# A change to a kernel

A Trainium2 kernel in Tile. Each change is traced through the code before it is run; then its result is given, and at the end why.

## The inputs

From the reference program:

~~~python
D_MODEL = 1024
BATCH = 1
SEQ = 512
DEPTH = 1
HEAD_DIM = 64
NSA_HEADS = 8
NSA_KV_GROUPS = 2
NSA_HPG = NSA_HEADS // NSA_KV_GROUPS
RWKV_HEADS = 8
D_NSA = NSA_HEADS * HEAD_DIM
D_RWKV = RWKV_HEADS * HEAD_DIM
D_MIX = D_NSA + D_RWKV
D_KV = NSA_KV_GROUPS * HEAD_DIM
CMP_BLOCK = 32
CMP_STRIDE = 16
CMP_HIDDEN = 128
SEL_BLOCK = 64
SEL_TOPN = 16
WINDOW = 512
Q_BLOCK = 128
N_BUCKETS = 32
MAX_DISTANCE = 128
LORA_W = 64
LORA_A = 64
LORA_G = 128
D_FF = 2816
CONV_W = 3
NORM_EPS = 1e-6
GN_EPS = 64e-5
NEG_INF = -1e30
FORCE_SCORE = 1e9
NSA_SPLITS = (D_NSA, D_KV, D_KV, D_KV, D_KV, D_KV, D_KV, 3 * NSA_HEADS)
RWKV_SPLITS = (D_RWKV, D_RWKV, D_RWKV, LORA_W, LORA_A, LORA_G)
D_NSA_IN = sum(NSA_SPLITS)
D_RWKV_IN = sum(RWKV_SPLITS)
D_IN = D_NSA_IN + D_RWKV_IN
kernel_name = 'hymba_nsa_rwkv7_convffn'
_first_inputs = setup_inputs
_narrow_inputs = setup_inputs
~~~

## The kernel

This version passes the check below. Parts that the changes do not touch are left out, as marked.

~~~python
# ... lines 1 to 5 stand in the diff
from concourse import mybir
from concourse._compat import with_exitstack
F32 = mybir.dt.float32
F32R = mybir.dt.float32r
AF = mybir.ActivationFunctionType
ALU = mybir.AluOpType
# ... lines 12 to 17 stand in the diff
for _n, _w in (("n1g", 8), ("n2g", 8), ("mu", 14), ("w0", 4), ("a0", 4), ("kk", 4), ("ka", 4), ("rk", 4),
               ("lnw", 4), ("lnb", 4), ("qg", 1), ("kg", 3), ("b1", 2), ("cb", 44), ("cw", 132)):
# ... lines 20 to 23 left out
_o = 0
for _n, _w in (("ident", 128), ("bones", 128), ("mask", 128), ("reset", 512), ("sel", 2), ("ones", 1), ("row", 1)):
# ... lines 26 to 37 stand in the diff
    def new(self, ap, tag):
        self.unborn[ap.tensor.name] = tag
# ... lines 40 to 63 left out
def hymba_kernel(ctx: ExitStack, tc: tile.TileContext, xT, wst, wf, wtA, wtB, wtC, fv, la, g2, relb, pos, cw1, cw2, cb2,
# ... lines 65 to 67 left out
    V, S, G, PE, SP = (_Eng(e, order) for e in (nc.vector, nc.scalar, nc.gpsimd, nc.tensor, nc.sync))
    if tap is None:
        tap = lambda name, ap: None
    P = ctx.enter_context(tc.tile_pool(name="P", bufs=1))
# ... lines 72 to 78 stand in the diff
        return T([128, 1024], dt, "H", name, NH)
    def t2(name, tag="t2"):
        return T([128, 528], F32, tag, name, {"t2": NT2, "zz": NZ, "t2g": NG}[tag])
    def zz(name):
        return t2(name, "zz")
    def sm(name, n, tag="sm"):
        return T([128, 64], F32, tag, name, NS if tag == "sm" else 4)[:, :n]
    def PS(tag):
        return order.new(ps.tile([128, 512], F32, tag=tag, name=tag, bufs=PSB[tag]), "ps_" + tag)
    def const(shape, dt, name):
        return P.tile(shape, dt, tag=name, name=name, bufs=1)
    def wunit(src, n):
        raw = T([128, 512], F32, "raw", "raw", NR)
        hi, lo = T([128, 512], F32R, "hi", "hi", NW), T([128, 512], F32R, "lo", "lo", NW)
        SP.dma_start(raw[:, :n], src)
        S.copy(out=hi[:, :n], in_=raw[:, :n])
        V.tensor_tensor(out=lo[:, :n], in0=raw[:, :n], in1=hi[:, :n].bitcast(F32), op=ALU.subtract)
        return hi, lo
    def wtiles(src, k0, k1):
        for k in range(k0, k1):
            if (k - k0) % 4 == 0:
                n = min(4, k1 - k)
                hi, lo = wunit(src[:, k * 128:(k + n) * 128], n * 128)
# ... lines 102 to 104 left out
        PE.matmul(out, wh, xh, start=first, stop=False)
        PE.matmul(out, wh, xl, start=False, stop=False)
        PE.matmul(out, wl, xh, start=False, stop=last)
    fvt = const([128, NFV], F32, "fvt")
    S.dma_start(fvt, fv)
    def fvc(name, i=0, rows=slice(0, 128)):
        o, w = FV[name]
        return fvt[rows, o + i:o + i + 1]
# ... lines 113 to 120 left out
    ident, ones, bones, sel, reset = ccs("ident"), ccs("ones"), ccs("bones"), ccs("sel"), ccs("reset")
    maskv = ccs("mask").rearrange("p (ar x) -> p ar x", ar=2)
    mhalf = const([128, 16], F32, "mhalf")
    G.memset(mhalf, -0.5)
    omm = const([128, 14], F32, "omm")
    V.tensor_scalar(out=omm, in0=fvs("mu"), scalar1=-1.0, scalar2=1.0, op0=ALU.mult, op1=ALU.add)
    hka, omka, hw0, ha0 = (const([128, 4], F32, n) for n in ("hka", "omka", "hw0", "ha0"))
    for dst, n in ((hka, "ka"), (hw0, "w0"), (ha0, "a0")):
        V.tensor_scalar(out=dst, in0=fvs(n), scalar1=0.5, scalar2=None, op0=ALU.mult)
    V.tensor_scalar(out=omka, in0=hka, scalar1=-1.0, scalar2=1.0, op0=ALU.mult, op1=ALU.add)
# ... lines 131 to 140 left out
    TH = const([128, 512], F32, "TH")
    SG = const([128, 512], F32, "SG")
    def bc(ap, shape):
        return ap.broadcast_to(shape)
    def rstd_bcast(ss_sb, rs, rsB, tag):
        pst = PS(tag)
        for tt in range(4):
            PE.matmul(pst[:, tt:tt + 1], ss_sb[:, tt * 128:(tt + 1) * 128], ones, start=True, stop=True)
        V.tensor_scalar(out=rs, in0=pst[:, 0:4], scalar1=1.0 / 1024, scalar2=1e-6, op0=ALU.mult, op1=ALU.add)
        G.tensor_tensor(out=rs, in0=rs, in1=mhalf[:, 0:4], op=ALU.pow)
        rbv = t2("rb")[:, 0:512].rearrange("p (a b) -> p a b", b=128)
        V.tensor_copy(rbv, bc(rs.rearrange("p (a b) -> p a b", b=1), [128, 4, 128]))
        psb = PS(tag)
        for tt in range(4):
# ... lines 155 to 161 stand in the diff
        if kt % 2 == 0:
            xh2, xl2 = H("XH", F32R), H("XL", F32R)
        c = slice(kt % 2 * 512, kt % 2 * 512 + 512)
# ... lines 165 to 168 left out
        S.activation(out=xh, in_=xr, func=AF.Identity, scale=fvc("n1g", kt))
        V.scalar_tensor_tensor(out=xl, in0=xr, scalar=fvc("n1g", kt), in1=xh.bitcast(F32), op0=ALU.mult,
                               op1=ALU.subtract)
        if kt == 0:
            S.activation(out=ssq, in_=xr, func=AF.Square)
        else:
            sq = t2("sq")[:, 0:512]
            S.activation(out=sq, in_=xr, func=AF.Square)
            G.tensor_tensor(out=ssq, in0=ssq, in1=sq, op=ALU.add)
        for half in range(2):
            hi, lo = wunit(wst[kt][:, half * 384:half * 384 + 384], 384)
            for i in range(3):
                w = slice(i * 128, i * 128 + 128)
# ... lines 182 to 196 stand in the diff
        zp = zz("zp")
        S.activation(out=zp[:, 0:512], in_=z[:, 0:512], func=AF.Copy, scale=fvc("mu", f))
        a, b = z[:, 1:513], zp[:, 0:512]
        if len(out.shape) == 3:
            a = a.rearrange("p (x y) -> p x y", y=out.shape[2])
            b = b.rearrange("p (x y) -> p x y", y=out.shape[2])
        V.scalar_tensor_tensor(out=out, in0=a, scalar=omm[:, f:f + 1], in1=b, op0=ALU.mult, op1=ALU.add)
    class J:
        pass
    JJ, GG = [J() for _ in range(4)], [J() for _ in range(2)]
    c16 = "p (c t) -> p c t"
    def krv(j):
# ... lines 209 to 222 stand in the diff
            gr.UV = [H("UV").rearrange("p (c j k) -> p c j k", c=4, j=2) for _ in range(2)]
            gr.At = H("At").rearrange("p (j a k) -> p j a k", j=2, a=4)
            gr.AV = H("AV").rearrange("p (a j k) -> p a j k", a=4, j=2)
            gr.Sb = H("Sb").rearrange("p (c j x) -> p c j x", c=4, j=2)
            gr.bv = H("bv").rearrange("p (j t) -> p j t", j=2)
        o.AR = H("AR").rearrange("p (c a t) -> p c a t", c=16, a=2)
        o.BKt = H("BKt").rearrange("p (c k) -> p c k", c=8)
        o.Ma = H("Ma").rearrange("p (h c x) -> p h c x", h=2, c=8)
# ... lines 231 to 236 stand in the diff
        S.activation(out=sgw, in_=pw, func=AF.Tanh, scale=0.5, bias=hw0[:, j:j + 1])
        V.tensor_scalar(out=sgw, in0=sgw, scalar1=0.5, scalar2=0.5, op0=ALU.mult, op1=ALU.add)
        pa = PS("rp")
        PE.matmul(pa, lat[64:128, j * 128:(j + 1) * 128], TH[64:128], start=True, stop=True)
        a = t2("a")[:, 0:512]
        S.activation(out=a, in_=pa, func=AF.Tanh, scale=0.5, bias=ha0[:, j:j + 1])
        V.tensor_tensor_scan(out=sgw, data0=reset, data1=sgw, initial=0.0, op0=ALU.mult, op1=ALU.add)
        W = t2("W")
        Wv = W.rearrange(c16, c=16)
        G.memset(Wv[:, :, 0:1], 1.0)
        S.activation(out=Wv[:, :, 1:33], in_=sgw.rearrange(c16, c=16), func=AF.Exp, scale=-DEC)
        iW = t2("iW")[:, 0:512]
# ... lines 249 to 265 stand in the diff
        kkn = t2("kkn")[:, 0:512]
        V.scalar_tensor_tensor(out=kkn, in0=K, scalar=fvc("kk", j), in1=pb, op0=ALU.mult, op1=ALU.mult)
        Af = t2("Af")[:, 0:512]
# ... lines 269 to 274 stand in the diff
                               op1=ALU.mult)
        S.activation(out=a, in_=a, func=AF.Identity, scale=hka[:, j:j + 1], bias=omka[:, j:j + 1])
# ... lines 277 to 307 stand in the diff
                for q in range(4):
                    cp = 4 * half + q
                    PE.matmul(pi[:, q * 128:(q + 1) * 128].rearrange("p (a c t) -> p a c t", a=2, c=2),
                              BK[rows, cp * 128:(cp + 1) * 128],
                              o.AR[rows, 2 * cp:2 * cp + 2].rearrange("p c a t -> p a c t"), start=True, stop=True)
                piv = pi.rearrange("p (q a x) -> p a q x", q=4, a=2)
# ... lines 314 to 319 stand in the diff
        Zd = dram.tile([2, 2, 16, 32, 32], F32, name=f"Zd{g}")
        Uh, Zh = H("U"), H("Z")
        for o in js:
            JJ[o].XT = H("XT").rearrange("p (h a x) -> p h a x", h=2, a=4)
# ... lines 324 to 330 left out
        for par in range(2):
            for c2 in range(2):
                p0 = 64 * par + 32 * c2
                SP.dma_start(Ub[p0:p0 + 32], Ld[c2].rearrange("s x t -> x s t"))
        for par in range(2):
            SP.dma_start(Zh[64 * par:64 * par + 64, 0:512], eye[:, par * 512:par * 512 + 512].broadcast_to([64, 512]))
        for j in js:
# ... lines 338 to 344 stand in the diff
                    for h2 in range(2):
# ... lines 346 to 351 stand in the diff
            V.tensor_tensor(out=tv, in0=bc(Zb[:, 0:r, jj:jj + 1], [128, r, n]),
                            in1=bc(Ub[:, jj:jj + 1, jj + 1:32], [128, r, n]), op=ALU.mult)
            V.tensor_tensor(out=Zb[:, 0:r, jj + 1:32], in0=Zb[:, 0:r, jj + 1:32], in1=tv, op=ALU.add)
        for par in range(2):
            SP.dma_start(Zd.rearrange("c j x (s e) t -> e (c j x) s t", e=2)[par], Zb[64 * par:64 * par + 64])
        for jj in range(2):
            o = JJ[js[jj]]
            xv = o.XT.rearrange("p h a x -> p (h a) x")
# ... lines 360 to 379 stand in the diff
        oo = [JJ[j] for j in js]
        gr.MRh, gr.MRl = (H(n, F32R).rearrange("p (j t) -> p j t", j=2) for n in ("MRh", "MRl"))
# ... lines 382 to 388 stand in the diff
            r2 = slice(64 * c2, 64 * c2 + 64)
            ru = slice(64 * c2, 64 * c2 + 32)
            cur, nxt = c % 4, (c + 1) % 4
            uv = gr.UV[cp // 4][:, cp % 4]
            if c:
                pu = PS("rw")
                for jj in range(2):
# ... lines 396 to 401 stand in the diff
                return
            sw = T([128, 128], F32, "sw", "sw", 2)
# ... lines 404 to 412 left out
            for h2 in range(2):
                rr = slice(64 * h2, 64 * h2 + 64)
                if c:
                    V.tensor_tensor(out=gr.Sb[rr, nxt, :, rr], in0=sw[rr, 0:128].rearrange(w2, j=2),
# ... lines 417 to 422 stand in the diff
                PE.matmul(py[64 * e:64 * e + 64, h * 64:(h + 1) * 64], oo[h // 2].Mr[:, h % 2, cp],
                          gr.UV[cp // 4][:, cp % 4, h // 2, (h % 2) * 64:(h % 2) * 64 + 64], start=(h == 0), stop=False,
                          skip_group_check=True)
            for c in (2 * cp, 2 * cp + 1):
                if c == 0:
                    continue
                r4 = slice(32 * (c % 4), 32 * (c % 4) + 32)
                for jj in range(2):
                    PE.matmul(py[r4, jj * 128:(jj + 1) * 128], oo[jj].AR[:, c, 1, :], gr.Sb[:, c % 4, jj],
                              start=False, stop=True, skip_group_check=True)
        def norm(py, tt):
            yv = py[:, 0:256].rearrange(h4, h=4)
            m8, v8 = sm("m8", 4, "smg"), sm("v8", 4, "smg")
            V.tensor_reduce(out=m8, in_=yv, axis=AX.X, op=ALU.add)
            V.tensor_scalar(out=m8, in0=m8, scalar1=-1.0 / 64, scalar2=None, op0=ALU.mult)
            yb = t2("yb", "t2g")
            yc, sq = yb[:, 0:256], yb[:, 256:512]
            for h in range(4):
                S.activation(out=sq[:, h * 64:(h + 1) * 64], in_=yv[:, h], func=AF.Square, bias=m8[:, h:h + 1],
                             accum_out=v8[:, h:h + 1])
            V.tensor_scalar(out=v8, in0=v8, scalar1=1.0 / 64, scalar2=64e-5, op0=ALU.mult, op1=ALU.add)
            G.tensor_tensor(out=v8, in0=v8, in1=mhalf[:, 0:4], op=ALU.pow)
# ... lines 445 to 451 stand in the diff
            for jj in range(2):
# ... lines 453 to 459 stand in the diff
            V.tensor_tensor(out=y1, in0=y1, in1=gr.bv[:, :, tsl], op=ALU.add)
# ... lines 461 to 475 stand in the diff
    S.dma_start(post, pos)
# ... lines 477 to 481 left out
    G.memset(zt, 0.0)
# ... lines 483 to 490 stand in the diff
        for g in range(2):
            rg = slice(64 * g, 64 * g + 64)
            S.copy(out=x2[0:64, g, 0:512], in_=kz[rg])
            V.tensor_copy(x2[64:128, g, 0:511], kz[rg, 1:512])
        xb = H("xb").rearrange("p (u g c) -> p u g c", u=16, g=2)
        G.memset(xb[:, :, :, 31:32], 0.0)
        for g in range(2):
            src = bass.AP(tensor=x2.tensor, offset=x2[:, g].offset, ap=[x2.ap[0], [2, 16], [16, 31]])
# ... lines 499 to 512 stand in the diff
        V.tensor_scalar(out=hu, in0=hu, scalar1=0.044715, scalar2=1.0, op0=ALU.mult, op1=ALU.add)
        V.tensor_tensor(out=hu, in0=hu, in1=hx, op=ALU.mult)
# ... lines 515 to 520 stand in the diff
        V.tensor_tensor(out=kc, in0=pc2[0:64, 0:64], in1=cb2t[:, kv * 64:kv * 64 + 64], op=ALU.add)
        if kv == 0:
            sq, ss = sm("sqc", 64)[0:64], sm("ssc", 1)[0:64]
            S.activation(out=sq, in_=kc, func=AF.Square, accum_out=ss)
            V.tensor_scalar(out=ss, in0=ss, scalar1=1.0 / 64, scalar2=1e-6, op0=ALU.mult, op1=ALU.add)
            G.tensor_tensor(out=ss, in0=ss, in1=mhalf[0:64, 0:1], op=ALU.pow)
# ... lines 527 to 532 stand in the diff
            V.scalar_tensor_tensor(out=K2c[:, 1], in0=pt[:, 0:64], scalar=fvc("kg", 0),
                                   in1=K2c[:, 0].bitcast(F32), op0=ALU.mult, op1=ALU.subtract)
        else:
            for g in range(2):
                for h4 in range(4):
                    S.copy(out=Vc[32 * h4:32 * h4 + 32, g, h4, 0:64], in_=kc[32 * g:32 * g + 32])
            for g in range(2):
                for h4 in range(4):
# ... lines 541 to 543 left out
                    V.tensor_tensor(out=Vc[ro, g, h4, 64:128], in0=vt[ro], in1=Vc[ro, g, h4, 0:64].bitcast(F32),
                                    op=ALU.subtract)
    ssq4 = const([128, 4, 12], F32, "ssq4")
    rq = const([128, 4, 12], F32, "rq")
# ... lines 548 to 556 stand in the diff
                tc_ = slice(tt * 128, tt * 128 + 128)
# ... lines 558 to 563 stand in the diff
            q = qs[tt // 2][:, tt % 2]
            sq = zz("sqn")
            if ci == 0:
                S.activation(out=q[:, 0:320], in_=p[:, 0:320], func=AF.Copy, scale=rs)
# ... lines 568 to 591 left out
    def nsa_norm():
        V.tensor_scalar(out=rq, in0=ssq4, scalar1=1.0 / 64, scalar2=1e-6, op0=ALU.mult, op1=ALU.add)
        for tt in range(4):
            G.tensor_tensor(out=rq[:, tt], in0=rq[:, tt], in1=mhalf[:, 0:12], op=ALU.pow)
        V.tensor_scalar(out=rq[:, :, 0:8], in0=rq[:, :, 0:8], scalar1=0.125, scalar2=None, op0=ALU.mult)
# ... lines 597 to 600 left out
    def posbias():
        for c0, m in ((0, 512), (512, 128)):
            o1 = zz("o1")[0:33, 0:m]
            SP.dma_start(o1, oh[:, c0:c0 + m])
            pbv = PS("mm")
            PE.matmul(pbv[0:8, 0:m], rbt, o1, start=True, stop=True)
            bs = zz("bs")[0:8, 0:m]
            V.tensor_copy(bs, pbv[0:8, 0:m])
            SP.dma_start(bvec[:, c0:c0 + m], bs)
        pbc = PS("mm")
        for half in range(2):
            o1 = zz("o1")[0:33, 0:512]
            SP.dma_start(o1, ohc[:, half * 512:half * 512 + 512])
            for i in range(4):
                PE.matmul(pbc[:, (4 * half + i) * 8:(4 * half + i) * 8 + 8], o1[:, i * 128:(i + 1) * 128], rbt,
                          start=True, stop=True)
        bs = sm("bsc", 64)
        V.tensor_copy(bs, pbc[:, 0:64])
        SP.dma_start(bcv.rearrange("i p h -> p i h"), bs.rearrange("p (i h) -> p i h", h=8))
    K2 = [[None, None], [None, None]]
    Q2 = [None] * 4
# ... lines 622 to 631 stand in the diff
                         identity=ident)
        k2_ = H("K2", F32R).rearrange("p (z s) -> p z s", z=2)
        K2[br][g] = k2_
# ... lines 635 to 647 stand in the diff
            pt = PS("rp")
            for a in range(2):
                for h in range(2):
                    PE.transpose(out=pt[:, (h * 2 + a) * 128:(h * 2 + a + 1) * 128],
                                 in_=qd[:, a, h].rearrange("p u d -> p (u d)"), identity=ident)
            ptv = pt.rearrange("p (h t) -> p h t", h=2)
            qo = q2_[:, :, th * 256:(th + 1) * 256]
# ... lines 655 to 660 stand in the diff
        G.memset(BC[:, :, 0], NEG)
        for qb in range(4):
            src = bass.AP(tensor=bcv.tensor, offset=bcv.offset + 64 * qb, ap=[[8, 8], [62 * 8, 16], [1, 248]])
            SP.dma_start(BC[:, qb, 1:32].rearrange("p c h -> p (c h)"), src)
        PcH, PcL = Pc[:] = [H(n, F32R).rearrange("p (g t) -> p g t", g=2) for n in ("PcH", "PcL")]
        for qb in range(4):
            qsl = slice(qb * 128, (qb + 1) * 128)
            pc = PS("mm")
# ... lines 669 to 673 left out
            L = zz("Lc")[:, 0:256]
# ... lines 675 to 683 left out
            V.tensor_tensor(out=z8, in0=z8, in1=gates[:, qb, :, 0], op=ALU.mult)
# ... lines 685 to 701 stand in the diff
                bt = H("bias")
                for h2 in range(2):
                    h = 4 * g + 2 * hp + h2
                    bias[h] = bt[:, h2 * 512:h2 * 512 + 512]
                    SP.dma_start(bias[h], bass.AP(tensor=bvec.tensor, offset=bvec.offset + 640 * h, ap=[[1, 128], [1, 512]]))
        st, Es = sm("st", 12), []
        for h4 in range(4):
            h = 4 * g + h4
            sc = PS("mm")
# ... lines 711 to 720 stand in the diff
        V.reciprocal(out=st[:, 0:4], in_=st[:, 8:12])
        V.tensor_tensor(out=st[:, 0:4], in0=st[:, 0:4], in1=gates[:, qb, 4 * g:4 * g + 4, 1 + br], op=ALU.mult)
# ... lines 723 to 740 stand in the diff
        of = zz("of")[:, 0:256].rearrange("p (a q) -> p a q", a=2)
        if qb == 0:
            MNh[g], MNl[g] = (H(n, F32R).rearrange("p (a t) -> p a t", a=2) for n in ("MNh", "MNl"))
        for h2 in range(2):
            a, b = (slice(0, 64), slice(64, 128)) if h2 == 0 else (slice(64, 128), slice(0, 64))
            S.copy(out=of[a], in_=otv[b, h2])
# ... lines 747 to 780 stand in the diff
        for n, t in (("MR", (GG[j // 2].MRh, GG[j // 2].MRl)), ("MN", (MNh[j // 2], MNl[j // 2]))):
            tap(f"{n}{j}h", t[0][:, j % 2])
            tap(f"{n}{j}l", t[1][:, j % 2])
    if upto < 5:
        return
# ... lines 786 to 797 stand in the diff
        SP.dma_start(xr, xT[:, m])
        V.tensor_tensor(out=x1[:, c], in0=p, in1=xr, op=ALU.add)
        S.activation(out=hh[:, c], in_=x1[:, c], func=AF.Identity, scale=fvc("n2g", m))
        V.scalar_tensor_tensor(out=hl[:, c], in0=x1[:, c], scalar=fvc("n2g", m), in1=hh[:, c].bitcast(F32),
                               op0=ALU.mult, op1=ALU.subtract)
        if m == 0:
            S.activation(out=ssq, in_=x1[:, c], func=AF.Square)
        else:
            sq = t2("sq2")[:, 0:512]
# ... lines 807 to 811 left out
    rstd_bcast(ssq, rstd2, rstdB, "py")
    acts = []
    for j in range(22):
# ... lines 815 to 821 stand in the diff
            G.memset(z[:, 0:2], 0.0)
            V.tensor_tensor(out=z[:, 2:514], in0=p, in1=rstdB, op=ALU.mult)
            u = t2("uf")[:, 0:512]
# ... lines 825 to 828 left out
        S.activation(out=us[1], in_=us[1], func=AF.Silu)
        V.tensor_tensor(out=us[0], in0=us[0], in1=us[1], op=ALU.mult)
        a = H("act", F32R)
        ah, al = a[:, 0:512], a[:, 512:1024]
        S.copy(out=ah, in_=us[0])
        V.tensor_tensor(out=al, in0=us[0], in1=ah.bitcast(F32), op=ALU.subtract)
        acts.append((ah, al))
# ... lines 836 to 842 stand in the diff
                mm3(pq[m], hi, lo, acts[k][0], acts[k][1], k == 0, k == 21)
            if k1 == 22:
                y = t2("y")[:, 0:512]
# ... lines 846 to 882 left out
    for ph in range(16):
# ... lines 884 to 888 left out
def _layout(I):
# ... lines 890 to 896 left out
    tiles = [w[:, r0 + 1536:r0 + 1664], w[:, r0 + 1664:r0 + 1792]]
# ... lines 898 to 925 left out
    pos = I["cmp_pos"][0].reshape(2, 16, 2, 64).transpose(2, 3, 0, 1).reshape(128, 32)
    cw1 = c(I["cmp_w1"][0].reshape(2, 16, 128, 128).transpose(0, 2, 1, 3)).reshape(2, 128, 2048)
# ... lines 928 to 933 left out
    K = _consts()
# ... lines 935 to 957 left out
~~~

## The check

Each version is built for the chip and then run in the instruction-level simulator with its race detector on. The run must end, and the outputs must be finite and agree with the reference within bounds. A version can fail by a data race, a semaphore race, a deadlock, NaN or inf, wrong values, a read of memory that it has not written, or a refusal by the build. The simulator fills memory that was never written with NaN and refuses most reads of bytes that still belong to an earlier tile. Tile gives a tile its slot at its first write; tiles of one tag take their slots in the order in which the code first writes them, while other ready work may be reordered; a deadlock over slots is found when the kernel is built.

## Change 1, to the kernel above

~~~diff
--- before.py
+++ after.py
@@ -1,5 +1,6 @@
 import math
 from contextlib import ExitStack
+from itertools import cycle
 import numpy as np
 import concourse.bass as bass
 import concourse.tile as tile
@@ -12,6 +13,7 @@
 AX = mybir.AxisListType
 T = 512
 NEG = -1e30
+WAIT_INV, WAIT_U, WAIT_S = 16, 0.9, 0.9
 DEC = math.exp(-0.5)
 FV = {}
 _o = 0
@@ -26,12 +28,6 @@
     CC[_n] = (_o, _w)
     _o += _w
 NCC = _o
-ORDER = ([("lora",), ("krv", 0), ("v", 0), ("krv", 1), ("prep", 0), ("v", 1), ("prep", 1), ("gate",), ("inv", 0),
-          ("nsa", 2, ("mm", "mm", "ot", "py")), ("nsa", 1, ("mm", "mm", "ot", "py")), ("chain", 0),
-          ("compress", 0), ("compress", 1), ("nsa", 0, ("mm", "mm", "ot", "rp")), ("norm",), ("pos",),
-          ("krv", 2), ("v", 2), ("krv", 3), ("v", 3), ("prep", 2), ("prep", 3), ("inv", 1), ("chain", 1)]
-         + [("key", br, g) for br in range(2) for g in range(2)] + [("query", i) for i in range(4)] + [("comp",)]
-         + [("attend", i) for i in range(16)])
 class _Order:
     def __init__(self, tc):
         self.tc, self.unborn, self.last = tc, {}, {}
@@ -72,7 +68,7 @@
     ps = ctx.enter_context(tc.tile_pool(name="ps", bufs=1, space=bass.MemoryType.PSUM))
     dram = ctx.enter_context(tc.tile_pool(name="dram", bufs=1, space=bass.MemoryType.DRAM))
     NH, NW, NR, NT2, NZ, NG, NS = 34, 3, 3, 8, 4, 2, 6
-    PSB = {"mm": 2, "rp": 2, "rw": 2, "py": 1, "ot": 1}
+    PSB = {"mm": 3, "rp": 2, "rw": 1, "py": 1, "ot": 1}
     def T(shape, dt, tag, name, bufs):
         return order.new(P.tile(shape, dt, tag=tag, name=name, bufs=bufs), tag)
     def H(name, dt=F32):
@@ -155,7 +151,7 @@
             PE.transpose(out=psb[:, tt * 128:(tt + 1) * 128], in_=rbv[:, tt], identity=ident)
         V.tensor_copy(rsB, psb)
     F0 = (0, 2, 3, 4, 5, 6)
-    pre = {f: PS(t) for f, t in zip(F0, ("rw", "rw", "py", "ot", "mm", "mm"))}
+    pre = {f: PS(t) for f, t in zip(F0, ("mm", "mm", "mm", "rw", "py", "ot"))}
     X = []
     ssq = rstdB
     for kt in range(8):
@@ -182,15 +178,30 @@
                 mm3(pre[F0[3 * half + i]], hi[:, w], lo[:, w], xh, xl, kt == 0, kt == 7)
     rstd_bcast(ssq, rstd, rstdB, "rp")
     tap("rstdB", rstdB)
+    MM3 = (0.65, 0)
+    def weave(main, fill):
+        for cost, wait in main:
+            yield cost, 0
+            while wait > 0:
+                c = next(fill, None)
+                if c is None:
+                    break
+                wait -= c[0]
+                yield c[0], 0
+        yield from fill
+    def chained(*parts):
+        for p in parts:
+            yield from p
     def proj_f(f):
         if f in pre:
             return pre.pop(f)
         p = PS("mm")
         for kt, hi, lo in wtiles(wf[f], 0, 8):
             mm3(p, hi, lo, X[kt][0], X[kt][1], kt == 0, kt == 7)
+            yield MM3
         return p
     def shift_mix(f, out):
-        p = proj_f(f)
+        p = yield from proj_f(f)
         z = zz("z")
         V.tensor_tensor(out=z[:, 1:513], in0=p, in1=rstdB, op=ALU.mult)
         G.memset(z[:, 0:1], 0.0)
@@ -209,14 +220,14 @@
         o = JJ[j]
         kr = H("KR")
         o.K, o.R = kr[:, 0:512], kr[:, 512:1024]
-        shift_mix(2 + 3 * j, o.K)
-        shift_mix(3 + 3 * j, o.R)
+        yield from shift_mix(2 + 3 * j, o.K)
+        yield from shift_mix(3 + 3 * j, o.R)
     def vproj(j):
         o = JJ[j]
         o.VV = H("VV")
         o.VVv = o.VV.rearrange("p (c s t) -> p c s t", c=16, s=2)
         G.memset(o.VVv[:, :, 0, :], 0.0)
-        shift_mix(4 + 3 * j, o.VVv[:, :, 1, :])
+        yield from shift_mix(4 + 3 * j, o.VVv[:, :, 1, :])
     def prep(j):
         o, gr, jj = JJ[j], GG[j // 2], j % 2
         if jj == 0:
@@ -231,6 +242,14 @@
         o.Mr = H("Mr").rearrange("p (h c x) -> p h c x", h=2, c=8)
         BK = H("BK")
         K, R, VV, VVv = o.K, o.R, o.VV, o.VVv
+        sq = t2("sqk")[:, 0:512]
+        S.activation(out=sq, in_=K, func=AF.Square, scale=fvc("kk", j))
+        pn = PS("rp")
+        for tt in range(4):
+            PE.matmul(pn[:, 2 * tt:2 * tt + 2], sq[:, tt * 128:(tt + 1) * 128], sel, start=True, stop=True)
+        r8 = sm("r8", 8)
+        V.tensor_scalar(out=r8, in0=pn[:, 0:8], scalar1=1e-24, scalar2=None, op0=ALU.max)
+        G.tensor_tensor(out=r8, in0=r8, in1=mhalf[:, 0:8], op=ALU.pow)
         pw = PS("rp")
         PE.matmul(pw, lat[0:64, j * 128:(j + 1) * 128], TH[0:64], start=True, stop=True)
         sgw = t2("sgw")[:, 0:512]
@@ -249,17 +268,10 @@
         S.activation(out=iW, in_=sgw, func=AF.Exp, scale=DEC)
         iW3 = iW.rearrange(c16, c=16)
         V.tensor_copy(wcs[:, j], Wv[:, :, 32])
-        sq = t2("sqk")[:, 0:512]
-        S.activation(out=sq, in_=K, func=AF.Square, scale=fvc("kk", j))
-        pn = PS("rp")
-        for tt in range(4):
-            PE.matmul(pn[:, 2 * tt:2 * tt + 2], sq[:, tt * 128:(tt + 1) * 128], sel, start=True, stop=True)
-        r8 = sm("r8", 8)
-        V.tensor_scalar(out=r8, in0=pn[:, 0:8], scalar1=1e-24, scalar2=None, op0=ALU.max)
-        G.tensor_tensor(out=r8, in0=r8, in1=mhalf[:, 0:8], op=ALU.pow)
         rb = t2("rbk")[:, 0:512]
         V.tensor_copy(rb.rearrange("p (h d) -> p h d", d=64),
                       bc(r8.rearrange("p (h o) -> p h o", o=1), [128, 8, 64]))
+        yield 2.2, 2.0
         pb = PS("rp")
         for tt in range(4):
             PE.transpose(out=pb[:, tt * 128:(tt + 1) * 128], in_=rb[:, tt * 128:(tt + 1) * 128], identity=ident)
@@ -269,6 +281,18 @@
         V.scalar_tensor_tensor(out=Af.rearrange(c16, c=16), in0=kkn.rearrange(c16, c=16), scalar=-1.0,
                                in1=Wv[:, :, 0:32], op0=ALU.mult, op1=ALU.mult)
         S.copy(out=o.AR[:, :, 0, :], in_=Af.rearrange(c16, c=16))
+        yield 0.9, 1.5
+        for half in range(2):
+            pt = PS("rp")
+            for q in range(4):
+                PE.transpose(out=pt[:, q * 128:(q + 1) * 128],
+                             in_=VV[:, half * 512 + q * 128:half * 512 + q * 128 + 128], identity=ident)
+            S.copy(out=gr.UV[half][:, :, jj], in_=pt.rearrange("p (a k) -> p a k", a=4))
+            yield 0.9, 0
+        pt = PS("rp")
+        for tt in range(4):
+            PE.transpose(out=pt[:, tt * 128:(tt + 1) * 128], in_=Af[:, tt * 128:(tt + 1) * 128], identity=ident)
+        S.copy(out=gr.At[:, jj], in_=pt.rearrange("p (a k) -> p a k", a=4))
         V.scalar_tensor_tensor(out=kkn, in0=a, scalar=1.0, in1=kkn, op0=ALU.add, op1=ALU.mult)
         BKv = BK.rearrange("p (c s t) -> p c s t", c=16, s=2)
         V.scalar_tensor_tensor(out=BKv[:, :, 0, :], in0=kkn.rearrange(c16, c=16), scalar=0.5, in1=iW3, op0=ALU.mult,
@@ -277,31 +301,12 @@
         V.tensor_tensor(out=K, in0=K, in1=a, op=ALU.mult)
         V.tensor_tensor(out=BKv[:, :, 1, :], in0=K.rearrange(c16, c=16), in1=iW3, op=ALU.mult)
         V.tensor_tensor(out=o.AR[:, :, 1, :], in0=R.rearrange(c16, c=16), in1=Wv[:, :, 1:33], op=ALU.mult)
-        V.scalar_tensor_tensor(out=R, in0=R, scalar=fvc("rk", j), in1=K, op0=ALU.mult, op1=ALU.mult)
-        pbn = PS("rp")
-        PE.matmul(pbn, bones, R, start=True, stop=True)
-        V.tensor_tensor(out=gr.bv[:, jj].rearrange(c16, c=16), in0=pbn.rearrange(c16, c=16), in1=VVv[:, :, 1, :],
-                        op=ALU.mult)
-        pt = PS("rp")
-        for tt in range(4):
-            PE.transpose(out=pt[:, tt * 128:(tt + 1) * 128], in_=Af[:, tt * 128:(tt + 1) * 128], identity=ident)
-        S.copy(out=gr.At[:, jj], in_=pt.rearrange("p (a k) -> p a k", a=4))
-        for half in range(2):
-            pt = PS("rp")
-            for q in range(4):
-                PE.transpose(out=pt[:, q * 128:(q + 1) * 128],
-                             in_=VV[:, half * 512 + q * 128:half * 512 + q * 128 + 128], identity=ident)
-            S.copy(out=gr.UV[half][:, :, jj], in_=pt.rearrange("p (a k) -> p a k", a=4))
+        yield 0.9, 1.5
         for half in range(2):
             src = t2("BKh")[:, 0:512]
             V.tensor_tensor(out=src.rearrange("p (c x) -> p c x", c=8),
                             in0=BK[:, half * 512:half * 512 + 512].rearrange("p (c x) -> p c x", c=8),
                             in1=bc(Wv[:, 8 * half:8 * half + 8, 32:33], [128, 8, 64]), op=ALU.mult)
-            pt = PS("rp")
-            for q in range(4):
-                PE.transpose(out=pt[:, q * 128:(q + 1) * 128], in_=src[:, q * 128:(q + 1) * 128], identity=ident)
-            S.copy(out=o.BKt[:, half * 4:half * 4 + 4], in_=pt.rearrange("p (a k) -> p a k", a=4))
-        for half in range(2):
             for h2 in range(2):
                 pi = PS("rp")
                 rows = slice(64 * h2, 64 * h2 + 64)
@@ -314,6 +319,18 @@
                 for ar, M in ((0, o.Ma), (1, o.Mr)):
                     V.tensor_tensor(out=M[:, h2, 4 * half:4 * half + 4], in0=piv[:, ar],
                                     in1=bc(maskv[:, ar:ar + 1], [128, 4, 64]), op=ALU.mult)
+                yield 0.9, 0.3
+            pt = PS("rp")
+            for q in range(4):
+                PE.transpose(out=pt[:, q * 128:(q + 1) * 128], in_=src[:, q * 128:(q + 1) * 128], identity=ident)
+            S.copy(out=o.BKt[:, half * 4:half * 4 + 4], in_=pt.rearrange("p (a k) -> p a k", a=4))
+            yield 0.9, 0
+        V.scalar_tensor_tensor(out=R, in0=R, scalar=fvc("rk", j), in1=K, op0=ALU.mult, op1=ALU.mult)
+        pbn = PS("rp")
+        PE.matmul(pbn, bones, R, start=True, stop=True)
+        V.tensor_tensor(out=gr.bv[:, jj].rearrange(c16, c=16), in0=pbn.rearrange(c16, c=16), in1=VVv[:, :, 1, :],
+                        op=ALU.mult)
+        yield 0.9, 0
     def inverse(g):
         js, gr = (2 * g, 2 * g + 1), GG[g]
         Ld = dram.tile([2, 32, 32, 32], F32, name=f"Ld{g}")
@@ -338,7 +355,7 @@
             G.memset(JJ[j].XT, 0.0)
         for jj in range(2):
             o = JJ[js[jj]]
-            pav = PS("rw")
+            pav = PS("rp")
             for tt in range(4):
                 for e in range(2):
                     cp = 2 * tt + e
@@ -346,6 +363,7 @@
                         PE.matmul(pav[64 * e:64 * e + 64, tt * 128 + h2 * 64:tt * 128 + h2 * 64 + 64], o.Ma[:, h2, cp],
                                   gr.UV[cp // 4][:, cp % 4, jj, h2 * 64:h2 * 64 + 64], start=True, stop=True)
             S.copy(out=gr.AV[:, :, jj], in_=pav.rearrange("p (a x) -> p a x", a=4))
+            yield 1.1, 0
         for jj in range(31):
             r, n = jj // 2 + 1, 31 - jj
             tv = tmp[:, 0:r, 0:n]
@@ -360,20 +378,23 @@
             for c4 in range(4):
                 src = Zd[c4 % 2, jj].rearrange("(x e) s t -> e s x t", e=2)[c4 // 2]
                 SP.dma_start(xv[32 * c4:32 * c4 + 32, :, 32 * c4:32 * c4 + 32], src)
+        yield 0, WAIT_INV
         for jj in range(2):
             o = JJ[js[jj]]
-            pg = PS("rw")
+            pg = PS("rp")
             for tt in range(4):
                 for h2 in range(2):
                     PE.matmul(pg[64 * h2:64 * h2 + 64, tt * 128:(tt + 1) * 128],
                               gr.At[:, jj, tt, h2 * 64:h2 * 64 + 64], o.XT[:, h2, tt], start=True, stop=True)
             S.copy(out=o.AR[:, :, 0, :], in_=pg.rearrange(c16, c=16))
-            pg = PS("rw")
+            yield 1.1, 0
+            pg = PS("rp")
             for tt in range(4):
                 for h2 in range(2):
                     PE.matmul(pg[:, tt * 128 + h2 * 64:tt * 128 + h2 * 64 + 64], o.XT[:, h2, tt],
                               gr.AV[:, tt, jj, h2 * 64:h2 * 64 + 64], start=True, stop=True)
             S.copy(out=gr.AV[:, :, jj], in_=pg.rearrange("p (a x) -> p a x", a=4))
+            yield 1.1, 0.3
         G.memset(gr.Sb, 0.0)
     def chain(g):
         js, gr = (2 * g, 2 * g + 1), GG[g]
@@ -382,7 +403,6 @@
         for t in (gr.MRh, gr.MRl):
             V.tensor_copy(t[:, 0, 0:1], zcol)
         h4, w2 = "p (h v) -> p h v", "p (j v) -> p j v"
-        py = None
         def step(c):
             cp, c2 = c // 2, c % 2
             r4 = slice(32 * (c % 4), 32 * (c % 4) + 32)
@@ -396,6 +416,7 @@
                     PE.matmul(pu[r4, jj * 128:(jj + 1) * 128], oo[jj].AR[:, c, 0, :], gr.Sb[:, cur, jj],
                               start=True, stop=True)
                 V.tensor_tensor(out=uv[ru], in0=pu[r4, 0:256].rearrange(w2, j=2), in1=gr.AV[r4, c // 4], op=ALU.add)
+                yield 0.3, WAIT_U
             else:
                 V.tensor_copy(uv[ru], gr.AV[r4, 0])
             if c == 15:
@@ -417,6 +438,7 @@
                                     in1=pdv[rr, :, rr], op=ALU.add)
                 else:
                     V.tensor_copy(gr.Sb[rr, nxt, :, rr], pdv[rr, :, rr])
+            yield 0.45, WAIT_S
         def y(py, cp):
             e = cp % 2
             for h in range(4):
@@ -445,7 +467,10 @@
             for h in range(4):
                 V.tensor_scalar(out=yc[:, h * 64:(h + 1) * 64], in0=yv[:, h], scalar1=m8[:, h:h + 1],
                                 scalar2=v8[:, h:h + 1], op0=ALU.add, op1=ALU.mult)
-            pt = PS("rw")
+            ycs[tt] = yc, sq.rearrange(w2, j=2)
+        def norm2(py, tt):
+            yc, y1 = ycs.pop(tt)
+            pt = py
             tsl = slice(tt * 128, (tt + 1) * 128)
             for jj in range(2):
                 PE.transpose(out=pt[:, jj * 128:(jj + 1) * 128], in_=yc[:, jj * 128:(jj + 1) * 128], identity=ident)
@@ -453,7 +478,7 @@
                 j = js[jj]
                 PE.matmul(pt[:, 256 + jj * 128:256 + (jj + 1) * 128], g2t[:, j * 128:(j + 1) * 128], SG[:, tsl],
                           start=True, stop=True)
-            y1 = t2("yn", "t2g")[:, 0:256].rearrange(w2, j=2)
+            yield 0.9, 0
             for jj in range(2):
                 S.activation(out=y1[:, jj], in_=pt[:, jj * 128:(jj + 1) * 128], func=AF.Identity,
                              scale=fvc("lnw", js[jj]), bias=fvc("lnb", js[jj]))
@@ -461,15 +486,24 @@
             V.tensor_tensor(out=y1, in0=y1, in1=pt[:, 256:512].rearrange(w2, j=2), op=ALU.mult)
             S.copy(out=gr.MRh[:, :, tsl], in_=y1)
             V.tensor_tensor(out=gr.MRl[:, :, tsl], in0=y1, in1=gr.MRh[:, :, tsl].bitcast(F32), op=ALU.subtract)
-        for cp in range(8):
-            step(2 * cp)
-            step(2 * cp + 1)
-            if cp % 2 == 0:
-                if cp:
-                    norm(py, cp // 2 - 1)
-                py = PS("py")
-            y(py, cp)
-        norm(py, 3)
+        ycs, pys = {}, {}
+        for cp in range(9):
+            if cp < 8:
+                yield from step(2 * cp)
+            if cp:
+                tt = (cp - 1) // 2
+                if cp % 2:
+                    if tt:
+                        yield from norm2(pys[tt - 1], tt - 1)
+                    pys[tt] = PS("py")
+                y(pys[tt], cp - 1)
+                yield 1.1, 0
+                if cp % 2 == 0:
+                    norm(pys[tt], tt)
+            if cp < 8:
+                yield from step(2 * cp + 1)
+        yield 0, 3
+        yield from norm2(pys[3], 3)
     Vc = const([128, 2, 4, 128], F32R, "Vc")
     K2c = const([128, 2, 64], F32R, "K2c")
     post = const([128, 32], F32, "post")
@@ -483,8 +517,11 @@
     for g in range(2):
         V.tensor_copy(Vc[:, g].rearrange("p h x -> p (h x)"), zt)
     def compress(kv):
+        w1s = [H("w1") for _ in range(2)]
+        for half in range(2):
+            SP.dma_start(w1s[half], cw1[kv, :, half * 1024:(half + 1) * 1024])
         x2 = H("X2").rearrange("p (g t) -> p g t", g=2)
-        p = proj_f(14 + kv)
+        p = yield from proj_f(14 + kv)
         kz = zz("kz")[:, 0:512]
         V.tensor_tensor(out=kz, in0=p, in1=rstdB, op=ALU.mult)
         G.memset(x2[64:128, :, 511:512], 0.0)
@@ -499,14 +536,15 @@
             V.tensor_tensor(out=xb[:, :, g, 0:31], in0=src,
                             in1=bc(post[:, kv * 16:kv * 16 + 16].rearrange("p (u o) -> p u o", o=1), [128, 16, 31]),
                             op=ALU.add)
+        yield 0, 3
         pc = PS("ot")
         for half in range(2):
-            w1 = H("w1")
-            SP.dma_start(w1, cw1[kv, :, half * 1024:(half + 1) * 1024])
+            w1 = w1s[half]
             for u8 in range(8):
                 u = 8 * half + u8
                 PE.matmul(pc[:, 0:64], w1[:, u8 * 128:(u8 + 1) * 128], xb[:, u].rearrange("p g c -> p (g c)"),
                           start=(u == 0), stop=(u == 15))
+        yield 1.8, 0
         hx, hu = sm("hx", 64), sm("hu", 64)
         S.activation(out=hx, in_=pc[:, 0:64], func=AF.Identity, bias=fvc("b1", kv))
         V.tensor_tensor(out=hu, in0=hx, in1=hx, op=ALU.mult)
@@ -515,6 +553,7 @@
         S.activation(out=hu, in_=hu, func=AF.Tanh, scale=math.sqrt(2.0 / math.pi))
         V.scalar_tensor_tensor(out=hx, in0=hu, scalar=1.0, in1=hx, op0=ALU.add, op1=ALU.mult)
         V.tensor_scalar(out=hx, in0=hx, scalar1=0.5, scalar2=None, op0=ALU.mult)
+        yield 0, 2.2
         pc2 = PS("ot")
         PE.matmul(pc2[0:64, 0:64], hx, cw2t[:, kv * 64:kv * 64 + 64], start=True, stop=True)
         kc = sm("kc", 64)[0:64]
@@ -527,6 +566,7 @@
             kd = zz("kd")[0:64, 0:128].rearrange("p (u d) -> p u d", u=2)
             for u in range(2):
                 V.tensor_scalar(out=kd[:, u], in0=kc, scalar1=ss, scalar2=None, op0=ALU.mult)
+            yield 0.2, 2.2
             pt = PS("ot")
             PE.transpose(out=pt[:, 0:64], in_=kd.rearrange("p u d -> p (u d)"), identity=ident[0:64, 0:64])
             S.activation(out=K2c[:, 0], in_=pt[:, 0:64], func=AF.Identity, scale=fvc("kg", 0))
@@ -548,9 +588,9 @@
     Vt = [H("Vt", F32R).rearrange("p (a g x) -> p a g x", a=4, g=2) for _ in range(2)]
     ksw = H("ksw").rearrange("p (a b x) -> p a b x", a=4, b=2)
     qs = [H("qs").rearrange("p (a x) -> p a x", a=2) for _ in range(2)]
-    def nsa(ci, tags):
+    def nsa(ci):
         wt, n = ((wtA, 344), (wtB, 320), (wtC, 384))[ci]
-        pp = [PS(t) for t in tags]
+        pp = [PS(t) for t in ("mm", "mm", "mm", "ot")]
         for kt in range(8):
             hi, lo = wunit(wt[kt], n)
             for tt in range(4):
@@ -558,6 +598,7 @@
                 PE.matmul(pp[tt][:, :n], X[kt][0][:, tc_], hi[:, :n], start=(kt == 0), stop=False)
                 PE.matmul(pp[tt][:, :n], X[kt][0][:, tc_], lo[:, :n], start=False, stop=False)
                 PE.matmul(pp[tt][:, :n], X[kt][1][:, tc_], hi[:, :n], start=False, stop=(kt == 7))
+                yield 0.48, 0
         for tt in range(4):
             rs = rstd[:, tt:tt + 1]
             p = pp[tt]
@@ -622,10 +663,11 @@
     def keys(br, g):
         kd = zz("kdup")[:, 0:512].rearrange("p (a u d) -> p a u d", a=4, u=2)
         i = 8 + 2 * br + g
-        V.tensor_tensor(out=kd, in0=bc(ksw[:, :, br, g * 64:g * 64 + 64].rearrange("p a (u d) -> p a u d", u=1),
+        G.tensor_tensor(out=kd, in0=bc(ksw[:, :, br, g * 64:g * 64 + 64].rearrange("p a (u d) -> p a u d", u=1),
                                        [128, 4, 2, 64]),
                         in1=bc(rq[:, :, i:i + 1].rearrange("p a (u d) -> p a u d", u=1), [128, 4, 2, 64]),
                         op=ALU.mult)
+        yield 0, 1
         pt = PS("rp")
         for tt in range(4):
             PE.transpose(out=pt[:, tt * 128:(tt + 1) * 128], in_=kd[:, tt].rearrange("p u d -> p (u d)"),
@@ -635,13 +677,14 @@
         S.activation(out=k2_[:, 0], in_=pt, func=AF.Identity, scale=fvc("kg", 1 + br))
         V.scalar_tensor_tensor(out=k2_[:, 1], in0=pt, scalar=fvc("kg", 1 + br), in1=k2_[:, 0].bitcast(F32),
                                op0=ALU.mult, op1=ALU.subtract)
+        yield 0.9, 0
     def queries(hp):
         q2_ = H("Q2", F32R).rearrange("p (h t) -> p h t", h=2)
         Q2[hp] = q2_
         for th in range(2):
             qd = zz("qd")[:, 0:512].rearrange("p (a h u d) -> p a h u d", a=2, h=2, u=2)
             for u in range(2):
-                V.tensor_tensor(out=qd[:, :, :, u],
+                G.tensor_tensor(out=qd[:, :, :, u],
                                 in0=qs[th][:, :, hp * 128:hp * 128 + 128].rearrange("p a (h d) -> p a h d", h=2),
                                 in1=bc(rq[:, 2 * th:2 * th + 2, 2 * hp:2 * hp + 2].rearrange(
                                     "p a (h o) -> p a h o", o=1), [128, 2, 2, 64]), op=ALU.mult)
@@ -655,6 +698,7 @@
             S.activation(out=qo, in_=ptv, func=AF.Identity, scale=fvc("qg"))
             V.scalar_tensor_tensor(out=qo[64:128], in0=ptv[64:128], scalar=fvc("qg", 0, slice(64, 128)),
                                    in1=qo[64:128].bitcast(F32), op0=ALU.mult, op1=ALU.subtract)
+            yield 0.9, 0
     Pc = [None] * 2
     def comp():
         BC = H("BC").rearrange("p (b c h) -> p b c h", b=4, c=32)
@@ -685,17 +729,22 @@
             if qb == 0:
                 V.tensor_tensor(out=z8, in0=z8, in1=bc(ccs("row"), [128, 8]), op=ALU.mult)
             V.tensor_tensor(out=Lv, in0=Lv, in1=bc(z8.rearrange("p (h o) -> p h o", o=1), [128, 8, 32]), op=ALU.mult)
+            yield 0.9, 4
             pt = PS("rp")
             for g in range(2):
                 PE.transpose(out=pt[:, g * 128:(g + 1) * 128], in_=L[:, g * 128:(g + 1) * 128], identity=ident)
             ptv = pt[:, 0:256].rearrange("p (g t) -> p g t", g=2)
             S.copy(out=PcH[:, :, qsl], in_=ptv)
             V.tensor_tensor(out=PcL[:, :, qsl], in0=ptv, in1=PcH[:, :, qsl].bitcast(F32), op=ALU.subtract)
+            yield 0.45, 0
     def back(ap, n):
         return bass.AP(tensor=ap.tensor, offset=ap[:, n - 1:n].offset, ap=[ap.ap[0], [-1, n]])
     MNh, MNl, bias = [None] * 2, [None] * 2, [None] * 8
     identv = ident.rearrange("p (o x) -> p o x", o=1)
-    def scores(g, qb, br):
+    units = [(g, qb, br) for g in range(2) for qb in range(4) for br in range(2)]
+    room = [(1, 2, 4, 4)[qb] for g, qb, br in units]
+    def scores(i):
+        g, qb, br = units[i]
         n = (qb + 1) * 128
         if qb == 0 and br == 0:
             for hp in range(2):
@@ -711,10 +760,15 @@
             lq = Q2[h // 2][:, h % 2, qb * 128:(qb + 1) * 128]
             for z in range(2):
                 PE.matmul(sc[:, 0:n], lq, K2[br][g][:, z, 0:n], start=(z == 0), stop=(z == 1))
-            L = t2("L")[:, 0:n]
+            per = 4 // room[i]
+            if h4 % per == 0:
+                E = t2("E")
+            L = E[:, h4 % per * n:h4 % per * n + n]
             V.tensor_tensor_reduce(out=L, in0=sc[:, 0:n], in1=back(bias[h], n), scale=1.0, scalar=-3e38,
                                    op0=ALU.add, op1=ALU.max, accum_out=st[:, h4:h4 + 1])
             Es.append(L)
+            if h4 < 3:
+                yield max(0.22, 2 * n / 2400), 0
         V.tensor_scalar(out=st[:, 4:8], in0=st[:, 0:4], scalar1=-1.0, scalar2=None, op0=ALU.mult)
         for h4 in range(4):
             S.activation(out=Es[h4], in_=Es[h4], func=AF.Exp, bias=st[:, 4 + h4:5 + h4], accum_out=st[:, 8 + h4:9 + h4])
@@ -723,18 +777,8 @@
         D = zz("D")[:, 0:512].rearrange("p (h x) -> p h x", h=4)
         G.tensor_tensor(out=D, in0=bc(identv, [128, 4, 128]), in1=bc(st[:, 0:4].rearrange("p (h o) -> p h o", o=1), [128, 4, 128]),
                         op=ALU.mult)
-        return Es, D
-    def values(g, qb, br, Es, D, ot):
-        for kb in range(qb + 1):
-            pt = PS("rp")
-            for h4 in range(4):
-                PE.matmul(pt[:, h4 * 128:(h4 + 1) * 128], Es[h4][:, kb * 128:(kb + 1) * 128], D[:, h4],
-                          start=True, stop=True)
-            ph, pl = T([128, 512], F32R, "hi", "ph", NW), T([128, 512], F32R, "lo", "pl", NW)
-            S.copy(out=ph, in_=pt)
-            V.tensor_tensor(out=pl, in0=pt, in1=ph.bitcast(F32), op=ALU.subtract)
-            for p in (ph, pl):
-                PE.matmul(ot, Vt[br][:, kb, g], p, start=False, stop=True, skip_group_check=True)
+        ready[i] = Es, D
+        yield max(0.22, 2 * n / 2400), 0
     def merge(g, qb, ot):
         qsl = slice(qb * 128, (qb + 1) * 128)
         otv = ot.rearrange("p (a h q) -> p h a q", a=2, h=2)
@@ -747,34 +791,83 @@
             V.tensor_tensor(out=of[a], in0=of[a], in1=otv[a, h2], op=ALU.add)
         S.copy(out=MNh[g][:, :, qsl], in_=of)
         V.tensor_tensor(out=MNl[g][:, :, qsl], in0=of, in1=MNh[g][:, :, qsl].bitcast(F32), op=ALU.subtract)
-    units = [(g, qb, br) for g in range(2) for qb in range(4) for br in range(2)]
     ready = {}
-    def attend(i):
-        for k in (i, i + 1):
-            if k < 16 and k not in ready:
-                ready[k] = scores(*units[k])
-        g, qb, br = units[i]
-        if br == 0:
-            ready["ot"] = ot = PS("ot")
-            qsl = slice(qb * 128, (qb + 1) * 128)
-            for h4 in range(4):
-                for z in range(2):
-                    PE.matmul(ot[:, h4 * 128:(h4 + 1) * 128], Vc[:, g, h4], Pc[z][:, g, qsl], start=(h4 == 0 and z == 0),
-                              stop=False, skip_group_check=True)
-        values(g, qb, br, *ready[i], ready["ot"])
-        if br == 1:
-            merge(g, qb, ready["ot"])
+    def attention():
+        ahead, late = [], None
+        begun = 0
+        def heads(upto, k):
+            nonlocal begun
+            while begun <= min(upto, 15):
+                ahead.append((begun, scores(begun)))
+                begun += 1
+            for _ in range(k):
+                while ahead:
+                    c = next(ahead[0][1], None)
+                    if c is not None:
+                        yield c
+                        break
+                    ahead.pop(0)
+        def product(g, qb, br, kb, ot, parts):
+            for p in parts:
+                PE.matmul(ot, Vt[br][:, kb, g], p, start=False, stop=True, skip_group_check=True)
+            if br == 1 and kb == qb:
+                merge(g, qb, ot)
+        yield from heads(0, 4)
+        yield from heads(1, 4)
+        for i, (g, qb, br) in enumerate(units):
+            used, top = room[i], i
+            while top < 15 and top < i + 3 and used + room[top + 1] <= NT2:
+                top += 1
+                used += room[top]
+            while i not in ready:
+                yield from heads(i, 1)
+            Es, D = ready.pop(i)
+            for kb in range(qb + 1):
+                pt = PS("rp")
+                for h4 in range(4):
+                    PE.matmul(pt[:, h4 * 128:(h4 + 1) * 128], Es[h4][:, kb * 128:(kb + 1) * 128], D[:, h4],
+                              start=True, stop=True)
+                ph, pl = T([128, 512], F32R, "hi", "ph", NW), T([128, 512], F32R, "lo", "pl", NW)
+                S.copy(out=ph, in_=pt)
+                V.tensor_tensor(out=pl, in0=pt, in1=ph.bitcast(F32), op=ALU.subtract)
+                yield 0.9, 0
+                yield from heads(top, (4, 2, 2, 1)[qb])
+                if late:
+                    product(*late)
+                    yield 0.45, 0
+                if br == 0 and kb == 0:
+                    ot = PS("ot" if qb % 2 else "mm")
+                    qsl = slice(qb * 128, (qb + 1) * 128)
+                    for h4 in range(4):
+                        for z in range(2):
+                            PE.matmul(ot[:, h4 * 128:(h4 + 1) * 128], Vc[:, g, h4], Pc[z][:, g, qsl],
+                                      start=(h4 == 0 and z == 0), stop=False, skip_group_check=True)
+                    yield 0.9, 0
+                late = (g, qb, br, kb, ot, (ph, pl))
+        product(*late)
+        yield 0.45, 0
     def lora():
-        shift_mix(0, TH)
+        yield from shift_mix(0, TH)
         S.activation(out=TH[0:64], in_=TH[0:64], func=AF.Tanh)
     def gate():
-        shift_mix(1, SG)
+        yield from shift_mix(1, SG)
         S.activation(out=SG, in_=SG, func=AF.Tanh, scale=0.5)
         V.tensor_scalar(out=SG, in0=SG, scalar1=0.5, scalar2=0.5, op0=ALU.mult, op1=ALU.add)
-    for name, *args in ORDER:
-        {"lora": lora, "gate": gate, "krv": krv, "v": vproj, "prep": prep, "inv": inverse, "chain": chain,
-         "compress": compress, "nsa": nsa, "norm": nsa_norm, "pos": posbias, "key": keys, "query": queries, "comp": comp,
-         "attend": attend}[name](*args)
+    def rest():
+        nsa_norm()
+        posbias()
+        yield 1.5, 0
+    def run(part):
+        for _ in part:
+            pass
+    run(chained(lora(), krv(0), vproj(0), krv(1)))
+    with tc.manual_schedule(engines={nc.tensor.engine}):
+        run(weave(chained(prep(0), prep(1), inverse(0), chain(0)),
+                  chained(vproj(1), gate(), nsa(2), nsa(1), weave(chained(compress(0), compress(1)), nsa(0)), rest(),
+                          krv(2), vproj(2), krv(3), vproj(3))))
+        run(weave(chained(prep(2), prep(3), inverse(1), chain(1)),
+                  chained(*(keys(br, g) for br in range(2) for g in range(2)), *(queries(i) for i in range(4)), comp(),
+                          attention())))
     for n, t in (("gates", gates), ("K2c", K2c), ("Vc", Vc), ("Q2", Q2[0])):
         tap(n, t)
     for j in range(4):
@@ -786,12 +879,15 @@
     mix = [(h[:, i], l[:, i]) for h, l in ((GG[0].MRh, GG[0].MRl), (MNh[0], MNl[0]), (GG[1].MRh, GG[1].MRl),
                                            (MNh[1], MNl[1])) for i in range(2)]
     X1, H2 = [], []
+    banks = cycle(("mm", "mm", "mm", "rp", "rp", "rw", "py", "ot"))
+    def bank():
+        return PS(next(banks))
     for m in range(8):
         if m % 2 == 0:
             x1 = H("x1")
             hh, hl = H("h2h", F32R), H("h2l", F32R)
         c = slice((m % 2) * 512, (m % 2) * 512 + 512)
-        p = PS(("mm", "rp", "rw")[m % 3])
+        p = bank()
         for k, hi, lo in wtiles(wout[m], 0, 8):
             mm3(p, hi, lo, mix[k][0], mix[k][1], k == 0, k == 7)
         xr = t2("xr2")[:, 0:512]
@@ -815,7 +911,7 @@
         us = []
         for half in range(2):
             f = half * 22 + j
-            p = PS(("mm", "rp", "rw")[j % 3])
+            p = bank()
             for kt, hi, lo in wtiles(fup[f], 0, 8):
                 mm3(p, hi, lo, H2[kt][0], H2[kt][1], kt == 0, kt == 7)
             z = t2("zf")
@@ -836,7 +932,7 @@
     KG = ((0, 8), (8, 16), (16, 22))
     for mp in range(4):
         ms = (2 * mp, 2 * mp + 1)
-        pq = {m: PS(("mm", "rp", "rw")[mp % 3]) for m in ms}
+        pq = {m: bank() for m in ms}
         seq = [(m, kg) for kg in KG for m in ms] if mp < 3 else [(m, kg) for m in ms for kg in KG]
         for m, (k0, k1) in seq:
             for k, hi, lo in wtiles(fdn[m], k0, k1):
~~~

### Trace

1. The diff, in order.
- `cycle` import, `WAIT_*` constants, and removal of `ORDER`.
- `PSB` becomes mm 3, rp 2, rw 1, py 1, ot 1.
- `pre` now maps features to mm, mm, mm, rw, py, ot.
- `weave` and `chained` are added; `proj_f`, `shift_mix`, `krv`, `vproj` become generators.
- `prep` is reordered with yields (tag rp; `sqk`, `r8`, `BKh`).
- `inverse` uses rp in place of rw.
- `chain`: yields; `norm` is split, with `norm2` reusing the `py` bank and the `sq` half of `yb`.
- `compress`: `w1s` is loaded early, with yields before `pc`, `pc2` and the last transpose (tag ot).
- `nsa`: fixed tags mm, mm, mm, ot, and a yield per token tile.
- `keys` and `queries`: the multiply moves to GpSimd.
- `scores`, `attention`: several heads share one `E` tile, with lookahead; `ot` alternates between tags ot and mm.
- The driver runs two weaves under `tc.manual_schedule(engines={nc.tensor.engine})`.
- The tail takes banks from a cycle.

2. PSUM total: 3+2+1+1+1 = 8 tiles of [128, 512] fp32, 2 KiB each. That is exactly the eight banks of the Trainium skill's PSUM page, so space closes.

3. Are the prologue projections all served? `pre` holds f = 0, 2, 3, 4, 5, 6. The first `run` calls `lora` (0), `krv(0)` (2, 3), `vproj(0)` (4) and `krv(1)` (5, 6). Every one comes from `pre.pop(f)`, and each bank is evacuated by `V.tensor_tensor(out=z[:, 1:513], in0=p, ...)`. The first weave starts with mm, rw, py and ot all freeable, without any further PE work.

4. First weave, main side: `prep` and `inverse` take rp; `chain` takes rw, py and whatever the omitted lines take. In `prep` each printed rp tile is filled and copied out before the next yield, for instance `pt` then `S.copy(out=gr.UV[half]...)`. Fill side: `vproj(1)`, `gate`, `nsa(2)`, `nsa(1)` use mm and ot, which the printed lines of the main side do not use. Here the two sides do not hold banks against each other.

5. `norm2` with `pt = py`: does the transpose overwrite y before `norm` has read it? `norm(pys[tt], tt)` is traced at even cp, and `norm2(pys[tt - 1], tt - 1)` at the next odd cp, before `pys[tt] = PS("py")`. The reads of `yv` come first in the program, so Tile's WAR tracking orders them. `y1` overlays the `sq` scratch, whose only use is as Square output earlier. For tt = 3, `norm` runs at cp = 8 and `norm2(pys[3], 3)` last. No y matmul falls between a tile's `norm` and `norm2`, so clearing written-bits is harmless.

6. Now the inner `weave(chained(compress(0), compress(1)), nsa(0))`. Two users of tag ot, which has one slot, are interleaved here. Does `nsa(0)` take the slot in the middle of `compress(0)`?
- `compress(0)` runs `yield from proj_f(14)`. Each trip yields `MM3 = (0.65, 0)`; with wait 0, no fill runs. All 8 trips finish, and `kz` evacuates the mm bank.
- Then comes `yield 0, 3`. `weave` yields (0, 0) and loops `while wait > 0: c = next(fill, None)` on `nsa(0)`.
- The first `next` executes `pp = [PS(t) for t in ("mm", "mm", "mm", "ot")]`, then kt = 0, tt = 0, cost 0.48. Remaining wait: 2.52, 2.04, 1.56, 1.08, 0.60, 0.12, then below zero. That is seven tiles: kt = 0 with tt = 0..3, and kt = 1 with tt = 0..2.
- The fourth issues `PE.matmul(pp[3][:, :n], ..., start=(kt == 0), ...)`, the first write of the ot tile. The single ot slot now belongs to `nsa(0)`.

7. `compress(0)` resumes with `pc = PS("ot")` and `PE.matmul(pc[:, 0:64], w1[...], ...)`. This first write needs the ot slot. Its release requires the last reader of `pp[3]`, in the `for tt in range(4): ... p = pp[tt]` epilogue. That epilogue needs `stop=(kt == 7)`, and the kt = 1..7 matmuls for tt = 3 are all emitted after the `pc` matmuls.

8. Can those later matmuls overtake the `pc` matmul? The driver encloses the weave in `tc.manual_schedule(engines={nc.tensor.engine})`. By its name and argument, and given that `weave` exists to place PE work by hand, TensorE keeps the traced order. The skill's TensorE page also has MATMULs start and complete in program order on the chip. The cycle is therefore: `pc` matmul waits for the slot, the slot waits for `pp[3]` at kt = 7, and that matmul sits behind `pc` on TensorE. Outer interleaving cannot break it, since it only inserts main-side work between items and leaves the inner order unchanged.

9. A second cycle of the same kind follows. `compress(0)` has waits 3, 2.2 and 2.2, which at 0.48 advance `nsa(0)` by 7+5+5 = 17 of its 32 matmul yields. Then `compress(1)` calls `proj_f(15)` with `p = PS("mm")`, while `pp[0..2]` hold all three mm slots. Its yields carry wait 0, so all 8 trips are emitted before `nsa(0)` moves. The old order ran `compress(0), compress(1)` fully before `nsa 0`, with tags mm, mm, ot, rp, and so never met this. Only a scheduler free to reorder PE could escape, and the first-write order within each tag would remain.

10. Remaining places. `G.tensor_tensor` in `keys` and `queries` reads `ksw`, `qs` and `rq` in SBUF and writes a zz tile in SBUF, so GpSimd touches no PSUM. In `scores`, for qb = 0, per = 4 and n = 128 use 512 columns of 528; qb = 1 has per = 2 and n = 256, also 512; qb = 2 and 3 use one tile per head. Room sums stay at most 8, matching `NT2`. In `attention` the zz `D` lookahead is at most i+3, four tiles against `NZ` = 4, while `merge` takes a zz `of` too. That could add tag pressure, but it lies after the cycle of step 7.

11. The tail's `cycle` has 3 mm, 2 rp, rw, py and ot, matching `PSB`. Each `bank()` tile is evacuated in its own trip, and a pair in `pq` never needs more slots than a tag has. This part closes on the cycle's own tag counts.

12. Weighing. No earlier fault shows in the printed lines: the prologue and the first fill parts have their banks. The first obstacle is the ot slot, taken by `nsa(0)` at kt = 0, tt = 3 and wanted by `pc` before `nsa(0)` can finish; the mm cycle in `compress(1)` stands behind it. Both are independent of timing once TensorE order is fixed. The doubt left is how strictly the builder's manual schedule holds that order, and the omitted `_Order` lines. The forecast is a slot deadlock found at build.

Verdict before the run: it deadlocks (chance of passing: 8 in 100).

### Result

The version deadlocked.

~~~text
DeadlockException: Deadlock detected!
Tile hi_1688 (needed by I-1691, InstTensorCopy from kernel.py::53) is waiting for a slot of tag 'hi' (without tag= or offset=, a tile's tag is its name) of pool 'P' (bufs=3); all of that tag's slots are held by hi_1537, hi_1593, hi_1658.
Tile raw_1840 (needed by I-1843, InstDMACopy from kernel.py::53) is waiting for a slot of tag 'raw' (without tag= or offset=, a tile's tag is its name) of pool 'P' (bufs=3); all of that tag's slots are held by raw_1687, raw_1714, raw_1763.
Tile ot_1559 (needed by I-1560, InstMatmult from kernel.py::53) is waiting for a slot of tag 'ot' (without tag= or offset=, a tile's tag is its name) of pool 'ps' (bufs=1); all of that tag's slots are held by ot_1486.
If the tiles on a line above must be live at the same time, raise bufs= for their tag or give some of them another tag.
  line 1049, in kernel: with tile.TileContext(nc, schedule_with_timeline_sim=True) as tc:
~~~

## Trying a fix

Steps 6 to 8 found it: `ot_1559`, wanted by I-1560, is `pc`; `ot_1486` is `pp[3]` of `nsa(0)`. The `hi` and `raw` lines are work stalled behind it. Step 9's mm cycle is the same slip, so `compress` needs banks that `nsa(0)` does not hold.

~~~diff
--- before.py
+++ after.py
@@ -193,8 +193,8 @@
         for p in parts:
             yield from p
-    def proj_f(f):
+    def proj_f(f, tag="mm"):
         if f in pre:
             return pre.pop(f)
-        p = PS("mm")
+        p = PS(tag)
         for kt, hi, lo in wtiles(wf[f], 0, 8):
             mm3(p, hi, lo, X[kt][0], X[kt][1], kt == 0, kt == 7)
@@ -522,5 +522,5 @@
             SP.dma_start(w1s[half], cw1[kv, :, half * 1024:(half + 1) * 1024])
         x2 = H("X2").rearrange("p (g t) -> p g t", g=2)
-        p = yield from proj_f(14 + kv)
+        p = yield from proj_f(14 + kv, "rp")
         kz = zz("kz")[:, 0:512]
         V.tensor_tensor(out=kz, in0=p, in1=rstdB, op=ALU.mult)
@@ -538,5 +538,5 @@
                             op=ALU.add)
         yield 0, 3
-        pc = PS("ot")
+        pc = PS("rp")
         for half in range(2):
             w1 = w1s[half]
@@ -545,7 +545,7 @@
                 PE.matmul(pc[:, 0:64], w1[:, u8 * 128:(u8 + 1) * 128], xb[:, u].rearrange("p g c -> p (g c)"),
                           start=(u == 0), stop=(u == 15))
-        yield 1.8, 0
         hx, hu = sm("hx", 64), sm("hu", 64)
         S.activation(out=hx, in_=pc[:, 0:64], func=AF.Identity, bias=fvc("b1", kv))
+        yield 1.8, 0
         V.tensor_tensor(out=hu, in0=hx, in1=hx, op=ALU.mult)
         V.tensor_scalar(out=hu, in0=hu, scalar1=0.044715, scalar2=1.0, op0=ALU.mult, op1=ALU.add)
@@ -555,5 +555,5 @@
         V.tensor_scalar(out=hx, in0=hx, scalar1=0.5, scalar2=None, op0=ALU.mult)
         yield 0, 2.2
-        pc2 = PS("ot")
+        pc2 = PS("rp")
         PE.matmul(pc2[0:64, 0:64], hx, cw2t[:, kv * 64:kv * 64 + 64], start=True, stop=True)
         kc = sm("kc", 64)[0:64]
@@ -568,5 +568,5 @@
                 V.tensor_scalar(out=kd[:, u], in0=kc, scalar1=ss, scalar2=None, op0=ALU.mult)
             yield 0.2, 2.2
-            pt = PS("ot")
+            pt = PS("rp")
             PE.transpose(out=pt[:, 0:64], in_=kd.rearrange("p u d -> p (u d)"), identity=ident[0:64, 0:64])
             S.activation(out=K2c[:, 0], in_=pt[:, 0:64], func=AF.Identity, scale=fvc("kg", 0))
~~~

`nsa(0)` keeps three mm banks and ot; `compress` takes one of two rp banks at a time. Only its projection spans yields, and the printed main-side rp tiles are read before the next yield, so the other slot suffices. PSUM stays at eight banks. Remaining risks are a left-out rp user in `chain` and the 34 H slots, with `w1s` now early, or a hidden fault in the second weave. A pass is somewhat likelier than not. Chance of passing: 66 in 100.

The patched version passed the check.

The run confirms that the `ot` deadlock is gone and that the check finds no other fault in the patched version, which was not run on a chip. The patch cures the fault for the check and keeps the overlap of `compress` with `nsa(0)`. It gives up one of the two rp banks to the projection across its eight trips. No run tested the projection's move to rp, or the earlier read of `pc`, alone.

## Why change 1 failed

The deciding rule comes from the check's text and the code: a tag deadlocks when all its slots are held, and each holder is freed only by work placed after the waiting instruction on an engine whose order is fixed. `tc.manual_schedule(engines={nc.tensor.engine})` evidently fixes that order here. Before the change, `ORDER` ran both `compress` parts before `("nsa", 0, ...)`, so neither met the other's banks.

On a chip. The build stops while the instructions are being ordered, so no program exists and nothing reaches a chip.

The trace in hindsight. Step 6 decided it, with steps 7 and 8 closing the cycle; their counts hold. Step 8 took the meaning of `manual_schedule` from its name, and the deadlock is consistent with a fixed order. Step 4 rested partly on left-out lines of `chain`. Step 9's second cycle on mm is not named by the message and was not run alone; the patched version does not have it, since `proj_f` takes rp for `compress`. The tag pressure of step 10 did not stop the patched version, which leaves those lines unchanged.

To carry over. When sequential parts become interleaved generators under a fixed engine order, list for each tag which part holds its slots across a yield, and check that the other part needs no more slots than are left free wherever the work that frees the held ones is placed later on that engine.
